# A change to a kernel

A Trainium2 kernel in Tile. Each change is traced through the code before it is run; then its result is given, and at the end why.

## The inputs

From the reference program:

~~~python
D_MODEL = 1024
BATCH = 1
SEQ = 1024
DEPTH = 1
GRID_W = 64
CTX_LEN = 256
EPS = 1e-6
N_MOD = 6
F_GROUPS = 8
F_GROUP_DIM = 128
F_WIDTH = F_GROUPS * F_GROUP_DIM
SSD_HEADS = 32
SSD_HEAD_DIM = 64
SSD_INNER = SSD_HEADS * SSD_HEAD_DIM
SSD_GROUPS = 4
SSD_HPG = SSD_HEADS // SSD_GROUPS
SSD_STATE = 128
SSD_BC = SSD_GROUPS * SSD_STATE
SSD_CONV = 3
SSD_CHUNK = 128
XBC_WIDTH = SSD_INNER + 2 * SSD_BC
D_FF = 2816
FFN_CONV = 3
IN_WIDTHS = (F_WIDTH, XBC_WIDTH, SSD_INNER, 2 * SSD_HEADS, D_MODEL, D_MODEL)
IN_TOTAL = F_WIDTH + XBC_WIDTH + SSD_INNER + 2 * SSD_HEADS + 2 * D_MODEL
kernel_name = "hybrid_fnet_ssd_convffn_dit_block"
_first_inputs = setup_inputs
_narrow_inputs = setup_inputs
~~~

The reference program's inputs, by name, type and shape:

~~~text
x: float32 [1, 1024, 1024]
c: float32 [1, 1024]
ctx: float32 [1, 256, 1024]
c_ctx: float32 [1024]
w_mod: float32 [1, 1024, 6144]
b_mod: float32 [1, 6144]
norm1_g: float32 [1, 1024]
w_in: float32 [1, 1024, 8256]
conv_ssd_w: float32 [1, 3, 3072]
conv_ssd_b: float32 [1, 3072]
dt_bias: float32 [1, 2, 32]
a_log: float32 [1, 2, 32]
d_skip: float32 [1, 32]
ssd_norm_g: float32 [1, 2048]
w_fa: float32 [1, 1024, 1024]
w_sb: float32 [1, 2048, 1024]
w_o: float32 [1, 1024, 1024]
norm2_g: float32 [1, 1024]
w_up: float32 [1, 1024, 5632]
conv_ffn_w: float32 [1, 3, 3, 5632]
conv_ffn_b: float32 [1, 5632]
w_down: float32 [1, 2816, 1024]
final_g: float32 [1024]
~~~

## The kernel

This version passes the check below. Parts that the changes do not touch are left out, as marked.

~~~python
import numpy as np
import concourse.bass as bass
import concourse.tile as tile
from concourse import mybir
F32 = mybir.dt.float32
F32R = mybir.dt.float32r
I32 = mybir.dt.int32
AF = mybir.ActivationFunctionType
ALU = mybir.AluOpType
PSUM = bass.MemoryType.PSUM
DRAM = bass.MemoryType.DRAM
D = 1024
T = 1024
TC = 256
KT = 8
EPS = 1e-6
HC = 1284
FD = 514
HS = 4160
NX = 24
NF = 44
def h4(ap):
    return ap.rearrange("p (h e) -> p h e", h=4)
def r32(ap):
    return ap.bitcast(F32)
class Block:
    def __init__(self, tc, a, outs=None, stop=99):
        self.tc, self.nc, self.a, self.stop = tc, tc.nc, a, stop
        self.dbg = outs or {}
    def split(self, src, hi, lo, eng=None):
        nc = self.nc
        nc.scalar.copy(out=hi, in_=src)
        (eng or nc.vector).tensor_tensor(out=lo, in0=src, in1=r32(hi), op=ALU.subtract)
    def mm3(self, out, wh, wl, xh, xl, start, stop):
        mm = self.nc.tensor.matmul
        mm(out, wh, xh, start=start, stop=False)
        mm(out, wh, xl, start=False, stop=False)
        mm(out, wl, xh, start=False, stop=stop)
    def ln_exp(self):
        self.tc.keep_in_program_order(self.nc.scalar.preload_act_table_set("natural_log_exp_and_others"))
    def rsqrt(self, vs, tmps, rs, refine=True):
        nc = self.nc
        for v, tmp in zip(vs, tmps):
            i = nc.scalar.activation(out=tmp, in_=v, func=AF.Ln)
            self.tc.keep_in_program_order(i)
        for tmp, r in zip(tmps, rs):
            i = nc.scalar.activation(out=r, in_=tmp, func=AF.Exp, scale=-0.5)
            self.tc.keep_in_program_order(i)
        for v, tmp, r in zip(vs, tmps, rs) if refine else ():
            self.newton(v, tmp, r)
    def newton(self, v, tmp, r):
        nc = self.nc
        nc.vector.tensor_tensor(out=tmp, in0=r, in1=r, op=ALU.mult)
        nc.vector.scalar_tensor_tensor(out=tmp, in0=tmp, scalar=-0.5, in1=v, op0=ALU.mult, op1=ALU.mult)
        nc.vector.scalar_tensor_tensor(out=r, in0=tmp, scalar=1.5, in1=r, op0=ALU.add, op1=ALU.mult)
    def run(self):
        tc = self.tc
        self.dram = tc.alloc_tile_pool(name="dram", bufs=1, space=DRAM)
        self.const = tc.alloc_tile_pool(name="const", bufs=1, side="left")
        self.wp = tc.alloc_tile_pool(name="wp", bufs=6, side="left")
        self.hs = tc.alloc_tile_pool(name="hs", bufs=6, side="left")
        self.wf = tc.alloc_tile_pool(name="wf", bufs=8, side="right")
        self.ps = tc.alloc_tile_pool(name="ps", bufs=8, space=PSUM)
        self.startup()
        self.fnet()
        self.wf.release()
        self.project()
        self.mixer()
        self.merge()
        self.ffn()
        for p in (self.wp, self.const, self.dram):
            p.release()
    def pool(self, name, bufs, side=None, space=None):
        kw = {"space": space} if space else {"side": side}
        return self.tc.alloc_tile_pool(name=name, bufs=bufs, reuse_waits="tile", **kw)
    def bank(self, name):
        return self.ps.tile([128, 512], F32, tag="b", name=name)
    def wslot(self, shape, dt, name):
        return self.wp.tile(shape, dt, tag="w", name=name)
    def load(self, out, src):
        return self.nc.sync.dma_start(out=out, in_=src)
    def startup(self):
        nc, a, const = self.nc, self.a, self.const
        mm = nc.tensor.matmul
        st = self.pool("st", 3, "right")
        cols = self.cols = const.tile([128, 128], F32, name="cols")
        self.load(cols, a["cols"])
        cc = const.tile([128, KT, 2], F32, name="cc")
        self.load(cc, a["cc"])
        ones = self.ones = const.tile([128, 128], F32, name="ones")
        nc.vector.memset(ones, 1.0)
        eps = self.eps = const.tile([128, 1], F32, name="eps")
        nc.vector.memset(eps, EPS)
        pin = self.tc.keep_in_program_order
        ident = self.ident = const.tile([128, 128], F32, name="ident")
        ctf = self.wslot([128, 128], F32, "ctf")
        self.load(ctf, a["ctab"])
        wfr = self.hs.tile([128, KT, 512], F32, tag="h", name="wfr")
        self.wc0 = self.hs.tile([128, KT, 2, 4, 65], F32R, tag="h", name="wc0")
        self.ws0 = self.hs.tile([128, KT, 2, 4, 64], F32R, tag="h", name="ws0")
        xt, wsc = [], []
        w2 = [self.hs.tile([128, 4, D], F32, tag="h", name="wsc") for _ in range(2)]
        def lw(k):
            wsc.append(w2[k // 4][:, k % 4])
            self.load(wsc[k], a["wmod"][k * 128:(k + 1) * 128, D:2 * D])
        def lf(i):
            self.load(wfr[:, 2 * i:2 * i + 2], a["wft"][0, 2 * i:2 * i + 2].rearrange("k p f -> p k f"))
        def lx(k):
            x = st.tile([128, T + 4], F32, tag="x", name="xt", bufs=KT)
            self.load(x, a["xct"][k][:, 0:T + 4])
            xt.append(x)
        wsh = self.wsh = []
        def ls(k):
            w = st.tile([128, D], F32, name="wsh", bufs=2) if k < 2 else self.wslot([128, D], F32, "wsh")
            self.load(w, a["wmod"][k * 128:(k + 1) * 128, 0:D])
            wsh.append(w)
        for f, n in ((lf, 4), (lw, KT), (ls, 2), (lx, KT)):
            for k in range(n):
                f(k)
        self.load(ident, a["ident"])
        ct = self.ct = self.wf.tile([128, 2, 128], F32R, name="ct", bufs=1)
        self.split(ctf, ct[:, 0], ct[:, 1])
        nc.gpsimd.memset(r32(self.ws0[:, :, :, :, 0:1]), 0.0)
        sc = self.sc = const.tile([128, KT, 2], F32, name="sc")
        nc.scalar.activation(out=sc, in_=cc, func=AF.Silu)
        hl = [self.wf_split(wfr[:, k]) for k in range(3)]
        macc = self.hs.tile([128, 4, D], F32, tag="h", name="macc")
        for k in range(KT):
            if k + 3 < KT:
                hl.append(self.wf_split(wfr[:, k + 3]))
            self.wf_mm(hl[k], self.wc0[:, k], self.ws0[:, k])
# ... lines 132 to 137 left out
            t = macc[:, 2 + k % 2 if k else 1]
            nc.scalar.activation(out=t, in_=wsc[k], func=AF.Copy, scale=sc[:, k, 1:2])
            if k:
                nc.gpsimd.tensor_tensor(out=macc[:, 1], in0=macc[:, 1], in1=t, op=ALU.add)
        g1 = self.g1 = const.tile([128, KT, 2], F32, name="g1")
        self.fronts, self.raws = [], []
        acc = st.tile([128, T], F32, tag="q", name="acc")
        for k in range(KT):
            sq = acc if k == 0 else st.tile([128, T], F32, tag="q", name="sq")
# ... lines 147 to 152 left out
        self.m01 = const.tile([128, 2, KT, 2], F32, name="m01")
        rstd = self.rstd = self.wf.tile([128, T], F32, name="rstd", bufs=1)
        tmp = st.tile([128, T], F32, tag="q", name="tmp")
# ... lines 156 to 176 left out
        def fold_in(k):
            x = xt[k]
            i = nc.vector.tensor_tensor(out=x[:, 0:T], in0=x[:, 0:T], in1=rstd, op=ALU.mult)
            if k % 2 == 0:
                shape = [128, 2, 512]
                fms.append(st.tile(shape, F32, tag="q", name="fm") if k < 6 else self.wslot(shape, F32, "fm"))
            f = nc.gpsimd.tensor_tensor(out=fms[k // 2][:, k % 2], in0=x[:, 0:512], in1=x[:, 1024:512:-1], op=ALU.subtract)
            pin(f)
            return i
        def fold_add(k):
            x = xt[k]
            return nc.vector.tensor_tensor(out=x[:, 0:513], in0=x[:, 0:513], in1=x[:, 1024:511:-1], op=ALU.add)
        fold = self.fold = [self.hs.tile([128, KT, FD], F32R, tag="h", name=f"fold{i}") for i in range(4)]
        def fold_g(k):
            x, g = xt[k], g1[:, k, 0:1]
            nc.scalar.activation(out=fold[0][:, k, 0:513], in_=x[:, 0:513], func=AF.Copy, scale=g)
            return nc.vector.scalar_tensor_tensor(out=fold[1][:, k, 0:513], in0=x[:, 0:513], scalar=g,
                                                  in1=r32(fold[0][:, k, 0:513]), op0=ALU.mult, op1=ALU.subtract)
        def fold_s(k):
            fm, g = fms[k // 2][:, k % 2], g1[:, k, 0:1]
            nc.scalar.activation(out=fm, in_=fm, func=AF.Copy, scale=g)
            hi = fold[2][:, k, 0:512]
            nc.scalar.copy(out=hi, in_=fm)
            f = nc.gpsimd.tensor_tensor(out=fold[3][:, k, 0:512], in0=fm, in1=r32(hi), op=ALU.subtract)
            pin(f)
# ... lines 202 to 211 left out
    def scale_cols(self, acc, j):
        nc = self.nc
        p = self.bank("pm")
        for n in range(KT):
            nc.tensor.matmul(p[:, 2 * n:2 * n + 2], acc[:, n * 128:(n + 1) * 128], self.ones[:, 0:2],
                             start=True, stop=True)
        m = self.m01[:, 1, :, j:j + 1]
        nc.vector.tensor_tensor(out=m, in0=p[:, 0:2 * KT].rearrange("p (k i) -> p k i", i=2)[:, :, 0:1],
                                in1=self.cols[:, KT:2 * KT].unsqueeze(2), op=ALU.add)
        nc.vector.scalar_tensor_tensor(out=self.g1[:, :, j:j + 1], in0=m, scalar=1.0,
                                       in1=self.cols[:, 48:56].unsqueeze(2), op0=ALU.add, op1=ALU.mult)
    def shift_mod(self, pm, k):
        for n in range(2):
            self.nc.tensor.matmul(pm[n][0:2, :], self.sc[:, k, :], self.wsh[k][:, n * 512:(n + 1) * 512],
                                  start=k == 0, stop=k == KT - 1)
    def shift_cols(self, mrow):
        nc = self.nc
        pt = self.bank("pt")
        for i in range(KT):
            nc.tensor.transpose(pt[:, 2 * i:2 * i + 2], mrow[0:2, i * 128:(i + 1) * 128], self.ident[0:2, 0:2])
        nc.vector.tensor_tensor(out=self.m01[:, 0], in0=pt[:, 0:2 * KT].rearrange("p (k j) -> p k j", k=KT),
                                in1=self.cols[:, 0:KT].unsqueeze(2).broadcast_to([128, KT, 2]), op=ALU.add)
    def wf_raw(self, k):
        raw = self.wslot([128, 512], F32, "wfr")
        self.load(raw, self.a["wft"][1, k])
        return raw
    def front(self, k):
        nc = self.nc
        if k + 2 < KT:
            self.raws.append(self.wf_raw(k + 2))
        wc = self.wf.tile([128, 2, 4, 65], F32R, tag="wc", name="wc", bufs=3)
        ws = self.wf.tile([128, 2, 4, 64], F32R, tag="ws", name="ws", bufs=8)
        nc.gpsimd.memset(r32(ws[:, :, :, 0:1]), 0.0)
        self.wf_mm(self.wf_split(self.raws[k]), wc, ws)
        self.fronts.append((wc, ws))
    def wf_split(self, raw, eng=None):
        hl = self.wslot([128, 2, 512], F32R, "wfhl")
        self.split(raw, hl[:, 0], hl[:, 1], eng)
        return hl
    def wf_mm(self, hl, wc, ws):
        pw = self.bank("pw")
        ct = self.ct
        for g in range(4):
            s = slice(g * 128, (g + 1) * 128)
            self.mm3(pw[:, s], hl[:, 0, s], hl[:, 1, s], ct[:, 0], ct[:, 1], True, True)
        pw = pw.rearrange("p (g c) -> p g c", g=4)
        self.split(pw[:, :, 0:65], wc[:, 0], wc[:, 1])
        self.split(pw[:, :, 65:128], ws[:, 0, :, 1:64], ws[:, 1, :, 1:64])
    def table(self, dst, src, n):
        t = self.wslot([128, FD], F32, "tab")
        self.load(t, src[:, n])
        self.split(t, dst[:, 0, n], dst[:, 1, n], self.nc.gpsimd)
    def fnet(self):
        nc, a = self.nc, self.a
        mm = nc.tensor.matmul
        p1 = self.pool("p1", 2, "right")
        alt = p1.tile([2, FD], F32, name="alt", bufs=1)
        self.load(alt, a["alt"])
        U, V = [], []
        u512 = p1.tile([2, 520], F32, name="u512", bufs=1)
        fold = self.fold
        def u_part(p, n, k, wc):
            s = slice(n * 128, min(n * 128 + 128, FD))
            self.mm3(p[0:s.stop - s.start, 0:260], fold[0][:, k, s], fold[1][:, k, s], wc[:, 0], wc[:, 1],
                     k == 0, k == KT - 1)
        def v_part(p, n, k, ws):
            s = slice(n * 128, n * 128 + 128)
            self.mm3(p[:, 0:256], fold[2][:, k, s], fold[3][:, k, s], ws[:, 0], ws[:, 1], k == 0, k == KT - 1)
        def u_out(p, n):
            pg = p[:, 0:260].rearrange("p (g c) -> p g c", g=4)
            um = [u[:, i, n, 0:256].rearrange("p (g c) -> p g c", g=4) for i in range(2)]
            self.split(pg[:, :, 0:64], um[0], um[1])
            ux = [u[:, i, n, 256:260].unsqueeze(2) for i in range(2)]
            self.split(pg[:, :, 64:65], ux[0], ux[1])
        def u4_out(p, hf):
            pg = p[0:2, 0:260].rearrange("p (g c) -> p g c", g=4)
            nc.vector.tensor_copy(out=u512[:, hf * 256:(hf + 1) * 256].rearrange("p (g c) -> p g c", g=4),
                                  in_=pg[:, :, 0:64])
            nc.vector.tensor_copy(out=u512[:, 512 + hf * 4:516 + hf * 4].unsqueeze(2), in_=pg[:, :, 64:65])
        for hf in range(2):
            u = p1.tile([128, 2, 4, 260], F32R, tag="uv", name="u", bufs=4)
            v = p1.tile([128, 2, 4, 256], F32R, tag="uv", name="v", bufs=4)
# ... lines 294 to 319 left out
            cosT = self.hs.tile([128, 2, 4, FD], F32R, tag="h", name="cosT")
            sinT = self.hs.tile([128, 2, 4, FD], F32R, tag="h", name="sinT")
# ... lines 322 to 343 left out
        e = self.hs.tile([128, 4, 2, FD], F32R, tag="h", name="e")
        o = self.hs.tile([128, 4, 2, FD], F32R, tag="h", name="o")
        e64 = p1.tile([8, FD], F32, name="e64", bufs=1)
        u64 = p1.tile([128, 2, 4, 8], F32R, name="u64", bufs=1)
        for hf in range(2):
# ... lines 349 to 372 left out
        rctx = p1.tile([128, TC], F32, name="rctx", bufs=1)
# ... lines 374 to 384 left out
        w64 = p1.tile([8, D], F32, name="w64", bufs=1)
        self.load(w64, a["w64"])
        self.bfd = self.dram.tile([KT, 128, T], F32, name="bfd")
        self.hl = [[self.hs.tile([128, 4, T], F32R, tag="h", name="hl") for _ in range(2)] for _ in range(2)]
        def prep(m):
            raw = self.wslot([128, 2, 512], F32, "war")
            self.load(raw, a["wfa"][m])
            sd = self.wslot([128, 2, 512], F32, "sd")
            nc.vector.tensor_tensor(out=sd[:, 0], in0=raw[:, 0], in1=raw[:, 1], op=ALU.add)
            nc.vector.tensor_tensor(out=sd[:, 1], in0=raw[:, 0], in1=raw[:, 1], op=ALU.subtract)
            wa = p1.tile([128, 2, 2, 512], F32R, tag="uv", name="wa", bufs=4)
            self.split(sd, wa[:, 0], wa[:, 1], nc.gpsimd)
            return wa[:, 0], wa[:, 1]
        nxt = prep(0)
        for m in range(KT):
# ... lines 400 to 412 left out
            osb = p1.tile([128, FD], F32, name="osb", bufs=1)
            bft = p1.tile([128, T], F32, tag="bft", name="bft")
# ... lines 415 to 426 left out
        self.hc = self.hs.tile([128, 2, KT, TC], F32R, tag="h", name="hc")
# ... lines 428 to 440 left out
    def modulate(self, k):
        nc = self.nc
        x = self.wslot([128, T], F32, "xr")
        self.load(x, self.a["xct"][k][:, 0:T])
        nc.vector.tensor_tensor(out=x, in0=x, in1=self.rstd, op=ALU.mult)
        nc.vector.tensor_scalar(out=x, in0=x, scalar1=self.g1[:, k, 0:1], scalar2=self.m01[:, 0, k, 0:1],
                                op0=ALU.mult, op1=ALU.add)
        self.split(x, self.hl[0][k // 4][:, k % 4], self.hl[1][k // 4][:, k % 4], nc.gpsimd)
    def chain(self, out, w, m, blk):
        wh, wl = w
        for k in range(KT):
            xh, xl = self.hcols(k, blk)
            self.mm3(out, wh[:, k, 0:m], wl[:, k, 0:m], xh, xl, k == 0, k == KT - 1)
    def hcols(self, k, blk):
        if blk == 2:
            return self.hc[:, 0, k], self.hc[:, 1, k]
        s = slice(blk * 512, blk * 512 + 512)
        return self.hl[0][k // 4][:, k % 4, s], self.hl[1][k // 4][:, k % 4, s]
    def weight(self, src, m=128, parts=1, raw=None):
        if raw is None:
            raw = self.wslot([128, KT, m], F32, "wraw")
        self.load(raw, src)
        wh = self.wslot([128, KT, m], F32R, "wh")
        wl = self.wslot([128, KT, m], F32R, "wl")
        for i in range(parts):
            s = slice(i * KT // parts, (i + 1) * KT // parts)
            self.split(raw[:, s], wh[:, s], wl[:, s], self.nc.gpsimd)
        return wh, wl
    def project(self):
# ... lines 470 to 472 left out
        self.bca = p2.tile([128, 160], F32, name="bca", bufs=1)
        self.load(self.bca, a["bca"])
        aneg = self.aneg = p2.tile([128, 64], F32, name="aneg", bufs=1)
        nc.scalar.activation(out=aneg, in_=self.bca[:, 64:128], func=AF.Exp)
        nc.vector.tensor_scalar_mul(aneg, aneg, -1.0)
        cw = self.cw = p2.tile([128, NX, 4], F32, name="cw", bufs=1)
        self.load(cw, a["cw"])
        nc.vector.tensor_scalar_mul(cw, cw, 0.5)
        self.sdg = p2.tile([128, 4, 8], F32, name="sdg", bufs=1)
        self.kk = sp.tile([128, 8, 32], F32, name="kk")
        self.wdec = sp.tile([128, 10, 64], F32, name="wdec")
        self.etot = sp.tile([128, 10, 64], F32, name="etot")
        self.qt = sp.tile([128, T], F32R, name="qt")
        self.xtd = dram.tile([8, 128, 10, 256], F32, name="xtd")
        self.btd = dram.tile([4, 128, 10, 128], F32, name="btd")
        self.csd = dram.tile([4, 8, 128, 2, 128], F32, name="csd")
        self.zd = dram.tile([16, 128, T], F32, name="zd")
        self.qtd = dram.tile([4, 2, 128, 512], F32, name="qtd")
# ... lines 491 to 500 left out
        for n, (kind, i) in enumerate(jobs):
            m = 64 if kind == "d" else 128
            nxt = self.weight(*src[jobs[n + 1][0]](jobs[n + 1][1])) if n + 1 < len(jobs) else None
            if kind == "z":
                z = p2.tile([128, T], F32, tag="z", name="z", bufs=2)
# ... lines 506 to 514 left out
            else:
                u = p2.tile([128, HC], F32, tag="s", name="u", bufs=6)
# ... lines 517 to 533 left out
        for _, f in posts:
            f()
        for _ in mods:
# ... lines 537 to 543 left out
    def post(self, kind, i, u):
# ... lines 545 to 551 left out
        c = p2.tile([128, HC], F32, tag="s", name="c", bufs=6)
# ... lines 553 to 558 left out
        t = p2.tile([128, HC], F32, tag="s", name="t", bufs=6)
# ... lines 560 to 566 left out
        if kind == "x":
            def f():
                if i % 2 == 0:
                    self.xtok = self.hs.tile([128, 10, 256], F32, tag="h", name="xtok")
                self.to_tok(t, self.xtok, (i % 2) * 128)
                if i % 2:
                    self.load(self.xtd[i // 2], self.xtok)
            return [(1, f)]
        def f():
            ct = self.keep.pop(i)
            btok = p2.tile([128, 10, 128], F32, name="btok", bufs=1)
            self.to_tok(t, btok, 0)
            self.load(self.btd[i], btok)
            sc = p2.tile([128, 8, 128], F32, name="sc", bufs=1)
            for q in range(2):
                p = self.bank("psc")
                for c in range(4):
                    s = slice((4 * q + c) * 128, (4 * q + c + 1) * 128)
                    mm(p[:, c * 128:(c + 1) * 128], t[:, s], ct[:, s], start=True, stop=True)
                nc.scalar.copy(out=sc[:, 4 * q:4 * q + 4].rearrange("p c l -> p (c l)"), in_=p)
            self.load(self.csd[i].rearrange("c p j l -> p c j l")[:, :, 1], sc)
            dg = p2.tile([128, T], F32, tag="z", name="dg", bufs=2)
            dg = dg.rearrange("p (c l) -> p c l", c=8)
            nc.gpsimd.tensor_tensor(out=dg, in0=sc, in1=self.ident.unsqueeze(1).broadcast_to([128, 8, 128]), op=ALU.mult)
            nc.vector.tensor_reduce(out=self.sdg[:, i], in_=dg, axis=mybir.AxisListType.X, op=ALU.add)
        return [(1, f)]
    def to_tok(self, v, dst, lo):
        nc = self.nc
        for c0, c1 in ((0, 4), (4, 8), (8, 10)):
            p = self.bank("ptr")
            for c in range(c0, c1):
                o = c * 128 + (2 if c >= 8 else 0)
                nc.tensor.transpose(p[:, (c - c0) * 128:(c - c0 + 1) * 128], v[:, o:o + 128], self.ident)
            w = c1 - c0
            eng = nc.scalar.copy if c0 else nc.vector.tensor_copy
            eng(out=dst[:, c0:c1, lo:lo + 128], in_=p[:, 0:w * 128].rearrange("p (c l) -> p c l", c=w))
    def dt_stage(self, raw):
        nc, a, p2 = self.nc, self.a, self.p2
        mm = nc.tensor.matmul
        S = [128, 10, 64]
        new = lambda name, tag="dt", bufs=5: p2.tile(S, F32, tag=tag, name=name, bufs=bufs)
# ... lines 608 to 640 left out
        def two():
            la, ln = st["la"], st["ln"]
            tri = p2.tile([128, 640], F32, tag="dt", name="tri", bufs=5)
# ... lines 644 to 663 left out
        def three():
            cum, ident = st["cum"], self.ident
            for c2 in range(2):
                qa = p2.tile([128, 640], F32R, tag="dt", name="qa", bufs=5)
                qa = qa[:, 0:512].rearrange("p (c d k h) -> p c d k h", c=4, d=2, k=2)
                for d in range(2):
                    self.split(half(cum, d)[:, 4 * c2:4 * c2 + 4], qa[:, :, d, 0], qa[:, :, d, 1])
                p = self.bank("pqt")
                for c in range(4):
                    nc.tensor.transpose(p[:, c * 128:(c + 1) * 128],
                                        r32(qa[:, c]).rearrange("p d k h -> p (d k h)"), ident)
                nc.scalar.copy(out=self.qt[:, c2 * 512:c2 * 512 + 512], in_=p)
        def rows(g, j):
            def f():
                src, ident = st["cum" if j else "q"], self.ident
                r = p2.tile([128, 640], F32R, tag="dt", name="r", bufs=5)
                r = r[:, 0:512].rearrange("p (d c k h) -> p d c k h", d=2, c=8, k=4)
                o = 2 if j == 0 else 0
                nc.gpsimd.memset(r32(r[:, :, :, 2 - o:4 - o]), 1.0)
                for d in range(2):
                    self.split(half(src, d)[:, 0:8, 8 * g:8 * g + 8], r[:, d, :, o], r[:, d, :, o + 1])
                def h():
                    p = self.bank("pqr")
                    for d in range(2):
                        for i in range(2):
                            nc.tensor.transpose(p[:, (2 * d + i) * 128:(2 * d + i + 1) * 128],
                                                r32(r[:, d, 4 * i:4 * i + 4]).rearrange("p c k h -> p (c k h)"), ident)
                    t = p2.tile([128, 512], F32, tag="z", name="qr", bufs=2)
                    nc.scalar.copy(out=t, in_=p)
                    self.load(self.qtd[g, j], t)
                return h
# ... lines 695 to 701 left out
    def mods(self):
        nc, a, p2 = self.nc, self.a, self.p2
        mm = nc.tensor.matmul
        self.mrd = self.dram.tile([1, D], F32, name="mrd")
        m234 = self.m234 = self.const.tile([128, 3, KT], F32, name="m234")
        for blk in (5, 2, 3, 4):
            for h in range(2):
                acc = p2.tile([128, 512], F32, name="macc")
                c0 = blk * D + h * 512
                for k in range(KT):
                    w = p2.tile([128, 512], F32, name="mw", bufs=2)
# ... lines 713 to 735 left out
        g2 = self.g2 = self.const.tile([128, KT], F32, name="g2")
# ... lines 737 to 739 left out
    def mixer(self):
        nc, a, dram = self.nc, self.a, self.dram
        self.ps.release()
        p3 = self.p3 = self.pool("p3", 2, "right")
        pa = self.pa = self.pool("pa", 1, space=PSUM)
        self.ysd = dram.tile([16, 128, T], F32, name="ysd")
        self.rsd = dram.tile([4, 128, T], F32, name="rsd")
        self.m1d = dram.tile([KT, 128, T], F32, name="m1d")
        self.sgd = dram.tile([KT, 128, T], F32, name="sgd")
        self.gsc = self.const.tile([128, 16], F32, name="gsc")
        nc.vector.tensor_scalar_mul(self.gsc, self.cols[:, 64:80], 0.5)
        self.mski = p3.tile([128, 128], I32, name="mski", bufs=1)
        self.load(self.mski, a["mski"])
        self.delta = p3.tile([128, 2, 4], F32, name="delta", bufs=1)
        self.load(self.delta, a["delta"])
        self.qtz = [p3.tile([128, 4, 512], F32R, name=f"qtz{i}", bufs=1) for i in range(2)]
# ... lines 756 to 760 left out
        def gate(upto):
            nonlocal done
            while done < min(upto, total):
                next(gates)
                done += 1
# ... lines 766 to 784 left out
        WHEN = (0, 0, 2, 2, 2, 1, 1, 1)
# ... lines 786 to 788 left out
        for q in range(64):
            u, c = divmod(q, 8)
            U = units[u]
# ... lines 792 to 822 left out
            if q == 58:
                box = self.hs.tile([128, 4, T], F32, tag="h", name="ybox")
# ... lines 825 to 839 left out
        box = self.hs.tile([128, 4, T], F32, tag="h", name="ybox")
# ... lines 841 to 845 left out
        for _ in gates:
# ... lines 847 to 852 left out
        tile = lambda name: self.pp.tile([128, 1024], F32, tag="u", name=name)
# ... lines 854 to 859 left out
        for _ in units[7].root:
# ... lines 861 to 864 left out
    def scaled(self, k, yh, yl, rs):
        for h in range(2):
            s = slice(h * 512, h * 512 + 512)
            y = self.k2([128, 512], F32, "ys")
            self.load(y, self.ysd[k][:, s])
            self.nc.vector.scalar_tensor_tensor(out=y, in0=y, scalar=self.gsc[:, k:k + 1], in1=rs[:, s],
                                                op0=ALU.mult, op1=ALU.mult)
            self.split(y, yh[:, s], yl[:, s])
    def wsplit(self, k, sw, early=False):
        w = self.wslot([128, 512], F32, "wsb")
        self.load(w, self.a["wsb"][k * 128:(k + 1) * 128, sw * 512:sw * 512 + 512])
        wl = self.wslot([128, 2, 512], F32R, "wsbs") if early else self.p4.tile([128, 2, 512], F32R, name="wsbs", bufs=4)
        self.split(w, wl[:, 0], wl[:, 1], self.nc.gpsimd)
        return wl
    def outer(self, acc, k, wl, yh, yl, ms=range(4), ends=(0, 15)):
        for m in ms:
            c = slice(m * 128, m * 128 + 128)
            for b in range(2):
                s = slice(b * 512, b * 512 + 512)
                self.mm3(acc[m][:, s], wl[:, 0, c], wl[:, 1, c], yh[:, s], yl[:, s], k == ends[0], k == ends[1])
    def pb(self, tag, name, bufs=1):
        return self.pa.tile([128, 512], F32, tag=tag, name=name, bufs=bufs)
    def k2(self, shape, dt, name):
        return self.p3.tile(shape, dt, tag="k2", name=name, bufs=18)
    def gates(self):
        nc, a = self.nc, self.a
        w = self.weight(a["wm"][40], parts=4)
        for n in range(16):
            i, j = divmod(n, 2)
            m = n + 1
            nxt = None
            if m < 16:
                raw = self.wslot([128, KT, 128], F32, "wraw")
                self.load(raw, a["wm"][40 + 8 * (m % 2) + m // 2])
                nxt = self.wslot([128, KT, 128], F32R, "wh"), self.wslot([128, KT, 128], F32R, "wl")
            for b in range(2):
                s = slice(b * 512, b * 512 + 512)
                p = self.pb("dense", "pg")
                for k in range(KT):
                    xh, xl = self.hcols(k, b)
                    self.mm3(p, w[0][:, k], w[1][:, k], xh, xl, k == 0, k == KT - 1)
                    if k % 2 and nxt:
                        s8 = slice(4 * b + k // 2, 4 * b + k // 2 + 1)
                        hi, lo = nxt[0][:, s8], nxt[1][:, s8]
                        q = nc.scalar.copy(out=hi, in_=raw[:, s8])
                        nc.gpsimd.tensor_tensor(out=lo, in0=raw[:, s8], in1=r32(hi), op=ALU.subtract)
                        self.tc.keep_in_program_order(q)
                    if k < KT - 1:
                        yield
                t = self.p3.tile([128, 512], F32, name="tg", bufs=2)
                nc.scalar.activation(out=t, in_=p, func=AF.Tanh, scale=0.5)
                if j == 0:
                    bf = self.p3.tile([128, 512], F32, name="bf", bufs=1)
                    self.load(bf, self.bfd[i][:, s])
                    nc.vector.scalar_tensor_tensor(out=t, in0=t, scalar=1.0, in1=bf, op0=ALU.add, op1=ALU.mult)
                self.load((self.m1d, self.sgd)[j][i][:, s], t)
                yield
            w = nxt
    def merge(self):
        nc, a = self.nc, self.a
        p4 = self.p4
        bank2 = lambda name: self.pp.tile([128, 1024], F32, tag="u", name=name)
        rs = {}
        def stream(k, sw):
            g = k // 4
            if (g > 1 or sw) and g not in rs:
                rs[g] = p4b.tile([128, T], F32, name="rs", bufs=4)
                self.load(rs[g], self.rsd[g])
            r = rs[g] if g in rs else self.rs01[g]
            y = p4.tile([128, T], F32, name="y", bufs=3)
            yh = p4.tile([128, T], F32R, name="yh", bufs=4)
# ... lines 936 to 938 left out
            yl = p4.tile([128, T], F32R, name="yl", bufs=4)
# ... lines 940 to 943 left out
        for sw in range(2):
# ... lines 945 to 947 left out
            for blk in [(k,) for k in ks[3:14]] + [(14, 15)] if sw == 0 else \
                    [tuple(ks[:2])] + [(k,) for k in ks[2:14]] + [tuple(ks[14:])]:
                if sw == 0 and blk[0] == 8:
# ... lines 951 to 953 left out
                    mg = [[mgp.tile([128, T], F32R, name=f"mg{i}_{m}") for m in range(KT)] for i in range(2)]
# ... lines 955 to 965 left out
                if 9 <= n < 13:
                    i = 4 * sw + len(gates)
                    m1 = p4b.tile([128, T], F32, tag="mt", name="m1", bufs=8)
                    self.tc.keep_in_program_order(self.load(m1, self.m1d[i]))
                    sg = p4b.tile([128, T], F32, tag="mt", name="sg", bufs=8)
# ... lines 971 to 981 left out
        self.h2 = [[h2p.tile([128, 4, T], F32R, name=f"h2_{i}{j}") for j in range(2)] for i in range(2)]
        p5 = self.pool("p5", 2, "left")
        self.latd = self.dram.tile([8, 128, D], F32, name="latd")
        self.p5, self.mgp = p5, mgp
        def untranspose(hf, pr, lats):
            p = bank2("ph")
            for j in range(2):
                for t in range(4):
                    o = t * 256 + j * 128
                    nc.tensor.transpose(p[:, o:o + 128], lats[2 * pr + j][:, t * 128:t * 128 + 128], self.ident)
            lt = p5.tile([128, 4, 256], F32, name="lt", bufs=1)
            nc.scalar.copy(out=lt, in_=p.rearrange("p (t n) -> p t n", t=4))
            self.load(self.latd[4 * hf:4 * hf + 4, :, pr * 256:pr * 256 + 256].rearrange("t p n -> p t n"), lt)
        def norm2(hf, acc, lats):
# ... lines 996 to 998 left out
            v = p5.tile([128, 512], F32, tag="sq", name="v", bufs=2)
            nc.vector.tensor_scalar(out=v, in0=p, scalar1=1.0 / D, scalar2=EPS, op0=ALU.mult, op1=ALU.add)
            tmp = p5.tile([128, 512], F32, tag="sq", name="vt", bufs=2)
            r = p5.tile([128, 512], F32, name="rs2", bufs=1)
# ... lines 1003 to 1020 left out
        def wo(n):
            return self.weight(a["wot"][n % KT] if n < 2 * KT else a["wup"][n - 2 * KT],
                               raw=p5.tile([128, KT, 128], F32, name="wor", bufs=3) if n > 1 else None)
        nxt = [wo(0), wo(1)]
        late = []
        for hf in range(2):
            s = slice(hf * 512, hf * 512 + 512)
            acc = p5.tile([128, 512], F32, name="ssq", bufs=1)
            lats = []
            for pr in range(4):
# ... lines 1031 to 1033 left out
                for j in range(2):
# ... lines 1035 to 1037 left out
                    lat = p5.tile([128, 512], F32, name="lat", bufs=10)
# ... lines 1039 to 1050 left out
                    for i in range(2) if both else [j]:
# ... lines 1052 to 1056 left out
                        sq = p5.tile([128, 512], F32, tag="sq", name="sq", bufs=2) if n else acc
# ... lines 1058 to 1065 left out
        self.nxt = nxt
    def ffn(self):
        nc, a = self.nc, self.a
        bank2 = lambda name: self.pp.tile([128, 1024], F32, tag="u", name=name)
        def chain(p, w, b, ks=range(KT)):
            s = slice(b * 512, b * 512 + 512)
            for k in ks:
                self.mm3(p[:, s], w[0][:, k], w[1][:, k], self.h2[0][k // 4][:, k % 4, s],
                         self.h2[1][k // 4][:, k % 4, s], k == 0, k == KT - 1)
        def conv(i, p):
            c = gt[i // 2] if i % 2 else p6.tile([128, T], F32, name="cg")
# ... lines 1077 to 1094 left out
        for _ in self.norm:
# ... lines 1096 to 1103 left out
        fw = gp.tile([128, NF, 10], F32, name="fw")
        self.load(fw, a["fw"])
        gt = [gp.tile([128, T], F32, name=f"g{i}") for i in range(NF // 2)]
        nxt = None
        for i in range(NF):
# ... lines 1109 to 1119 left out
            conv(i, ps[i])
        def pair(k, tg, wd, gh, eng):
            raw = self.wslot([128, D], F32, "wdr")
            self.load(raw, a["wdn"][k * 128:(k + 1) * 128, :])
            self.split(raw, *wd, eng)
            self.split(gt[k][:, tg * 512:tg * 512 + 512], gh[:, 0], gh[:, 1], nc.gpsimd)
            return k, wd, gh
# ... lines 1127 to 1131 left out
        m5 = p7.tile([128, D], F32, name="m5", bufs=1)
        self.load(m5, self.mrd.broadcast_to([128, D]))
        fg = p7.tile([128, D], F32, name="fg", bufs=1)
        self.load(fg, a["fg"])
        def stream(k, tg):
            wd = p7.tile([128, 2, D], F32R, name="wd", bufs=5)
            gh = p7.tile([128, 2, 512], F32R, name="gh", bufs=5)
            return pair(k, tg, (wd[:, 0], wd[:, 1]), gh, nc.vector)
        blocks = [(0, 1, 2)] + [(k,) for k in range(3, 18)] + [(18, 19, 20, 21)]
        for tg in range(2):
# ... lines 1142 to 1144 left out
            acc = [[pq.tile([128, 512], F32, tag="q", name="pd") for _ in range(2)] if tg else
# ... lines 1146 to 1155 left out
            for t in range(4):
# ... lines 1157 to 1159 left out
                o = p7.tile([128, D], F32, name="o", bufs=3)
                ss = p7.tile([128, 4], F32, name="ss", bufs=4)
# ... lines 1162 to 1185 left out
class Unit:
    def __init__(self, b, u):
        self.b, self.u = b, u
        self.root = None
        self.g, self.hf = u // 2, u % 2
        nc, a, p3 = b.nc, b.a, b.p3
        box = b.hs.tile([128, 4096], F32, tag="h", name="xb")
# ... lines 1193 to 1197 left out
        self.sel = p3.tile([128, 2, 256], F32R, name="sel", bufs=2)
        nc.gpsimd.tensor_copy(out=self.sel, in_=sraw)
        self.bd = [None, None]
        self.W, self.Y, self.ex = {}, {}, {}
        if self.hf == 0:
# ... lines 1203 to 1207 left out
            b.qtb = p3.tile([128, 2, 2, 128], F32, name="qtb", bufs=1)
            b.load(b.qtb.rearrange("p d i s -> p (d i s)"), b.qtd[self.g, 1])
            b.sqa = b.wslot([128, T], F32, "sqa")
        self.qta, self.qtb, self.sqa = b.qta, b.qtb, b.sqa
    def bc(self, t, c, d):
        o = d * 32 + 4 * self.u
        return t[:, c, o:o + 4].unsqueeze(2).broadcast_to([128, 4, 64])
    def state(self, c, d, nxt):
        return State(self, c, d, nxt)
    def entries(self):
        st = self.state
        self.eb, self.pre = {}, [None, None]
        return [[st(8, 0, 9), st(9, 1, 8)], [st(9, 0, 0), st(8, 1, 7)]] + [[st(c, 1, c - 1 if c > 1 else None)]
                                                                         for c in range(7, 0, -1)]
    def quad(self, qd):
        b = self.b
        nc = b.nc
        self.bd[qd] = [b.k2([128, 4, 128], F32R, "bd") for _ in range(2)]
        for d, bd in enumerate(self.bd[qd]):
            nc.gpsimd.tensor_tensor(out=bd, in0=self.qtb[:, d, qd].unsqueeze(1).broadcast_to([128, 4, 128]),
                                    in1=b.delta[:, self.hf].unsqueeze(2).broadcast_to([128, 4, 128]), op=ALU.mult)
    def front(self, c):
        b, u = self.b, self.u
        nc, p3 = b.nc, b.p3
        mm = nc.tensor.matmul
        qd, r = divmod(c, 4)
        cs = self.cs = p3.tile([128, 2, 128], F32, name="cs", bufs=4)
        b.load(cs, b.csd[self.g, c])
        if c % 2 == 0:
            ps = slice(c * 128, c * 128 + 256)
            self.ex[c // 2] = ex = [b.k2([128, 2, 256], F32, "ex") for _ in range(2)]
            for d in range(2):
                p = b.pb("misc", "pex")
                for t in range(2):
                    mm(p[:, t * 256:t * 256 + 256], self.sel[:, d, t * 128:t * 128 + 128], b.qt[:, ps],
                       start=True, stop=True)
                nc.scalar.activation(out=ex[d], in_=p.rearrange("p (t l) -> p t l", t=2), func=AF.Exp)
        pf, pg = b.pb("fg", "pf", 2), b.pb("fg", "pfg", 2)
        for p, d in ((pf, 0), (pg, 1)):
            mm(p, self.qta[:, r, d, qd], self.bd[qd][d].rearrange("p h l -> p (h l)"), start=True, stop=True)
        hv = lambda x: x.rearrange("p (h l) -> p h l", h=4)
        nc.vector.copy_predicated(out=hv(pf), mask=b.mski.unsqueeze(1).broadcast_to([128, 4, 128]), data=hv(pg))
        w = b.k2([128, 4, 128], F32, "w")
        nc.scalar.activation(out=w, in_=hv(pf), func=AF.Exp)
        self.W[c] = (w, cs)
    def mask(self, c):
        b, u = self.b, self.u
        nc = b.nc
        w, cs = self.W[c]
        nc.vector.tensor_tensor(out=w, in0=w, in1=cs[:, 1].unsqueeze(1).broadcast_to([128, 4, 128]), op=ALU.mult)
        kk = b.kk[:, c, 4 * u:4 * u + 4].unsqueeze(2).broadcast_to([128, 4, 128])
        nc.vector.copy_predicated(out=w, mask=b.ident.bitcast(I32).unsqueeze(1).broadcast_to([128, 4, 128]), data=kk)
    def off(self, c):
# ... lines 1261 to 1263 left out
        if c % 2 == 0:
            self.zt = b.k2([128, 2, 256], F32, "zt")
            b.load(self.zt, b.zd[2 * u:2 * u + 2, :, c * 128:c * 128 + 256].rearrange("t p l -> p t l"))
            self.yo = b.k2([128, 2, 256], F32, "yo")
        po = b.pb("off", "po")
        pov = po.rearrange("p (d t l) -> p d t l", d=2, t=2)
        for d, e in ((1, self.eb.pop(c)), (0, self.ef)):
            for t in range(2):
                nc.tensor.matmul(pov[:, d, t], e[:, t * 128:t * 128 + 128], cs[:, 0], start=True, stop=True)
        lo = (c % 2) * 128
        om = b.k2([128, 2, 2, 128], F32, "om")
        for d in (1, 0):
            nc.vector.tensor_tensor(out=om[:, d], in0=pov[:, d], in1=self.ex[c // 2][d][:, :, lo:lo + 128], op=ALU.mult)
        self.Y[c] = (om, self.zt, self.yo)
    def diag(self, c):
        b, xb = self.b, self.xb
        w = self.W.pop(c)[0]
        self.pd = b.pb("diag", "pd")
        for t in range(2):
            for j in range(2):
                h = 2 * t + j
                b.nc.tensor.matmul(self.pd[64 * j:64 * j + 64, t * 128:t * 128 + 128], xb[:, c, h * 64:h * 64 + 64],
                                   w[:, h], start=True, stop=True)
    def join(self, c):
        om = self.Y[c][0]
        self.b.nc.vector.tensor_tensor(out=om[:, 0], in0=om[:, 0], op=ALU.add,
                                       in1=self.pd[:, 0:256].rearrange("p (t l) -> p t l", t=2))
    def gate(self, c):
        nc = self.b.nc
        om, zt, yo = self.Y[c]
        lo = (c % 2) * 128
        y = om[:, 0]
        nc.gpsimd.tensor_tensor(out=y, in0=y, in1=om[:, 1], op=ALU.add)
        yz = yo[:, :, lo:lo + 128]
        nc.gpsimd.tensor_tensor(out=yz, in0=y, in1=zt[:, :, lo:lo + 128], op=ALU.mult)
    def post(self, c):
        b, u = self.b, self.u
        nc, p3 = b.nc, b.p3
        yo = self.Y.pop(c)[2]
        lo = (c % 2) * 128
        yz = yo[:, :, lo:lo + 128]
        s2 = p3.tile([128, 2, 128], F32, name="s2", bufs=1)
        nc.scalar.activation(out=s2, in_=yz, func=AF.Square)
        sq = self.sqa[:, c * 128:c * 128 + 128]
        if self.hf == 0:
            nc.gpsimd.tensor_tensor(out=sq, in0=s2[:, 0], in1=s2[:, 1], op=ALU.add)
        else:
            for t in range(2):
                nc.gpsimd.tensor_tensor(out=sq, in0=sq, in1=s2[:, t], op=ALU.add)
        if c % 2:
            b.load(b.ysd[2 * u:2 * u + 2, :, (c - 1) * 128:(c + 1) * 128].rearrange("t p l -> p t l"), yo)
    def norm(self, c, p=None):
        b = self.b
        nc = b.nc
        if self.hf == 1 and c % 4 == 3:
            last = p is not None
            p = b.pb("misc", "pn") if p is None else p
            hs = [slice(i * 512, i * 512 + 512) for i in range(2)]
            v = [self.sqa[:, s] for s in hs]
            nc.tensor.matmul(p, b.ones, v[c // 4], start=True, stop=True)
            nc.vector.tensor_scalar(out=v[c // 4], in0=p, scalar1=0.25 / 512, scalar2=EPS, op0=ALU.mult, op1=ALU.add)
            if c == 7:
                self.root = self.roots(last)
# ... lines 1327 to 1340 left out
class State:
    def __init__(self, unit, c, d, nxt):
        self.unit, self.c, self.d, self.nxt = unit, c, d, nxt
    def weigh(self):
        U, c, d = self.unit, self.c, self.d
        b = U.b
        nc = b.nc
        self.xw = b.p3.tile([128, 256], F32, name="xw", bufs=4)
        nc.vector.tensor_tensor(out=h4(self.xw), in0=h4(U.xb[:, c, 0:256]), in1=U.bc(b.wdec, c, d), op=ALU.mult)
    def mm(self):
        U = self.unit
        self.p = U.b.pb("st", "pst", 2)
        U.b.nc.tensor.matmul(self.p[:, 0:256], U.xb[:, self.c, 256:384], self.xw, start=True, stop=True)
    def rec(self):
        U, c, d, nxt = self.unit, self.c, self.d, self.nxt
        b = U.b
        nc = b.nc
        tile = lambda: b.p3.tile([128, 256], F32, tag="eb" if d else "ef", name="ent", bufs=11 if d else 4)
# ... lines 1359 to 1390 left out
    wf = w_in[:, :1024].reshape(KT, 128, 2, 4, 128)
# ... lines 1392 to 1431 left out
def kernel(**inputs):
    import concourse.bacc as bacc
    from concourse.bass_utils import run_bass_kernel_spmd
    arrays = {f"in_{n}": np.ascontiguousarray(v) for n, v in layouts(inputs).items()}
    nc = bacc.Bacc("TRN2", target_bir_lowering=False, num_devices=1, dynamic_dma_scratch_size=1024)
    a = {n[3:]: nc.dram_tensor(n, v.shape, mybir.dt.from_np(v.dtype), kind="ExternalInput").ap()
         for n, v in arrays.items()}
    a["out"] = nc.dram_tensor("out", (T, D), F32, kind="ExternalOutput").ap()
    with tile.TileContext(nc, schedule_with_timeline_sim=True) as tc:
        Block(tc, a).run()
    r = run_bass_kernel_spmd(nc, [arrays], core_ids=[0])
    return r.results[0]["out"].reshape(1, T, D)
~~~

## The check

Each version is built for the chip and then run in the instruction-level simulator with its race detector on. The run must end, and the outputs must be finite and agree with the reference within bounds. A version can fail by a data race, a semaphore race, a deadlock, NaN or inf, wrong values, a read of memory that it has not written, or a refusal by the build. The simulator fills memory that was never written with NaN and refuses most reads of bytes that still belong to an earlier tile. Tile gives a tile its slot at its first write; tiles of one tag take their slots in the order in which the code first writes them, while other ready work may be reordered; a deadlock over slots is found when the kernel is built.

## Change 1, to the kernel above

~~~diff
--- before.py
+++ after.py
@@ -93,7 +93,7 @@
         nc.vector.memset(eps, EPS)
         pin = self.tc.keep_in_program_order
         ident = self.ident = const.tile([128, 128], F32, name="ident")
-        ctf = self.wslot([128, 128], F32, "ctf")
+        ctf = self.ct = self.wf.tile([128, 128], F32, name="ct", bufs=1)
         self.load(ctf, a["ctab"])
         wfr = self.hs.tile([128, KT, 512], F32, tag="h", name="wfr")
         self.wc0 = self.hs.tile([128, KT, 2, 4, 65], F32R, tag="h", name="wc0")
@@ -118,17 +118,12 @@
             for k in range(n):
                 f(k)
         self.load(ident, a["ident"])
-        ct = self.ct = self.wf.tile([128, 2, 128], F32R, name="ct", bufs=1)
-        self.split(ctf, ct[:, 0], ct[:, 1])
         nc.gpsimd.memset(r32(self.ws0[:, :, :, :, 0:1]), 0.0)
         sc = self.sc = const.tile([128, KT, 2], F32, name="sc")
         nc.scalar.activation(out=sc, in_=cc, func=AF.Silu)
-        hl = [self.wf_split(wfr[:, k]) for k in range(3)]
         macc = self.hs.tile([128, 4, D], F32, tag="h", name="macc")
         for k in range(KT):
-            if k + 3 < KT:
-                hl.append(self.wf_split(wfr[:, k + 3]))
-            self.wf_mm(hl[k], self.wc0[:, k], self.ws0[:, k])
+            self.wf_mm(wfr[:, k], self.wc0[:, k], self.ws0[:, k])
             c = sc[:, k, 0:1]
             if k:
                 nc.vector.scalar_tensor_tensor(out=macc[:, 0], in0=wsc[k], scalar=c, in1=macc[:, 0],
@@ -242,18 +237,13 @@
         wc = self.wf.tile([128, 2, 4, 65], F32R, tag="wc", name="wc", bufs=3)
         ws = self.wf.tile([128, 2, 4, 64], F32R, tag="ws", name="ws", bufs=8)
         nc.gpsimd.memset(r32(ws[:, :, :, 0:1]), 0.0)
-        self.wf_mm(self.wf_split(self.raws[k]), wc, ws)
+        self.wf_mm(self.raws[k], wc, ws)
         self.fronts.append((wc, ws))
-    def wf_split(self, raw, eng=None):
-        hl = self.wslot([128, 2, 512], F32R, "wfhl")
-        self.split(raw, hl[:, 0], hl[:, 1], eng)
-        return hl
-    def wf_mm(self, hl, wc, ws):
+    def wf_mm(self, raw, wc, ws):
         pw = self.bank("pw")
-        ct = self.ct
         for g in range(4):
             s = slice(g * 128, (g + 1) * 128)
-            self.mm3(pw[:, s], hl[:, 0, s], hl[:, 1, s], ct[:, 0], ct[:, 1], True, True)
+            self.nc.tensor.matmul(pw[:, s], raw[:, s], self.ct, start=True, stop=True)
         pw = pw.rearrange("p (g c) -> p g c", g=4)
         self.split(pw[:, :, 0:65], wc[:, 0], wc[:, 1])
         self.split(pw[:, :, 65:128], ws[:, 0, :, 1:64], ws[:, 1, :, 1:64])
@@ -885,7 +875,7 @@
     def pb(self, tag, name, bufs=1):
         return self.pa.tile([128, 512], F32, tag=tag, name=name, bufs=bufs)
     def k2(self, shape, dt, name):
-        return self.p3.tile(shape, dt, tag="k2", name=name, bufs=18)
+        return self.p3.tile(shape, dt, tag="k2", name=name, bufs=14)
     def gates(self):
         nc, a = self.nc, self.a
         w = self.weight(a["wm"][40], parts=4)
@@ -903,8 +893,8 @@
                 for k in range(KT):
                     xh, xl = self.hcols(k, b)
                     self.mm3(p, w[0][:, k], w[1][:, k], xh, xl, k == 0, k == KT - 1)
-                    if k % 2 and nxt:
-                        s8 = slice(4 * b + k // 2, 4 * b + k // 2 + 1)
+                    if k % 4 == 3 and nxt:
+                        s8 = slice(4 * b + k // 4 * 2, 4 * b + k // 4 * 2 + 2)
                         hi, lo = nxt[0][:, s8], nxt[1][:, s8]
                         q = nc.scalar.copy(out=hi, in_=raw[:, s8])
                         nc.gpsimd.tensor_tensor(out=lo, in0=raw[:, s8], in1=r32(hi), op=ALU.subtract)
@@ -1224,8 +1214,9 @@
         nc = b.nc
         self.bd[qd] = [b.k2([128, 4, 128], F32R, "bd") for _ in range(2)]
         for d, bd in enumerate(self.bd[qd]):
-            nc.gpsimd.tensor_tensor(out=bd, in0=self.qtb[:, d, qd].unsqueeze(1).broadcast_to([128, 4, 128]),
-                                    in1=b.delta[:, self.hf].unsqueeze(2).broadcast_to([128, 4, 128]), op=ALU.mult)
+            for h in range(4):
+                nc.scalar.activation(out=bd[:, h], in_=self.qtb[:, d, qd], func=AF.Copy,
+                                     scale=b.delta[:, self.hf, h:h + 1])
     def front(self, c):
         b, u = self.b, self.u
         nc, p3 = b.nc, b.p3
@@ -1235,13 +1226,13 @@
         b.load(cs, b.csd[self.g, c])
         if c % 2 == 0:
             ps = slice(c * 128, c * 128 + 256)
-            self.ex[c // 2] = ex = [b.k2([128, 2, 256], F32, "ex") for _ in range(2)]
+            self.ex[c // 2] = ex = p3.tile([128, 2, 2, 256], F32, name="ex", bufs=2)
             for d in range(2):
                 p = b.pb("misc", "pex")
                 for t in range(2):
                     mm(p[:, t * 256:t * 256 + 256], self.sel[:, d, t * 128:t * 128 + 128], b.qt[:, ps],
                        start=True, stop=True)
-                nc.scalar.activation(out=ex[d], in_=p.rearrange("p (t l) -> p t l", t=2), func=AF.Exp)
+                nc.scalar.activation(out=ex[:, d], in_=p.rearrange("p (t l) -> p t l", t=2), func=AF.Exp)
         pf, pg = b.pb("fg", "pf", 2), b.pb("fg", "pfg", 2)
         for p, d in ((pf, 0), (pg, 1)):
             mm(p, self.qta[:, r, d, qd], self.bd[qd][d].rearrange("p h l -> p (h l)"), start=True, stop=True)
@@ -1272,8 +1263,7 @@
                 nc.tensor.matmul(pov[:, d, t], e[:, t * 128:t * 128 + 128], cs[:, 0], start=True, stop=True)
         lo = (c % 2) * 128
         om = b.k2([128, 2, 2, 128], F32, "om")
-        for d in (1, 0):
-            nc.vector.tensor_tensor(out=om[:, d], in0=pov[:, d], in1=self.ex[c // 2][d][:, :, lo:lo + 128], op=ALU.mult)
+        nc.vector.tensor_tensor(out=om, in0=pov, in1=self.ex[c // 2][:, :, :, lo:lo + 128], op=ALU.mult)
         self.Y[c] = (om, self.zt, self.yo)
     def diag(self, c):
         b, xb = self.b, self.xb
@@ -1300,18 +1290,17 @@
         b, u = self.b, self.u
         nc, p3 = b.nc, b.p3
         yo = self.Y.pop(c)[2]
-        lo = (c % 2) * 128
-        yz = yo[:, :, lo:lo + 128]
-        s2 = p3.tile([128, 2, 128], F32, name="s2", bufs=1)
-        nc.scalar.activation(out=s2, in_=yz, func=AF.Square)
-        sq = self.sqa[:, c * 128:c * 128 + 128]
+        if c % 2 == 0:
+            return
+        s2 = b.k2([128, 2, 256], F32, "s2")
+        nc.scalar.activation(out=s2, in_=yo, func=AF.Square)
+        sq = self.sqa[:, (c - 1) * 128:(c + 1) * 128]
         if self.hf == 0:
             nc.gpsimd.tensor_tensor(out=sq, in0=s2[:, 0], in1=s2[:, 1], op=ALU.add)
         else:
             for t in range(2):
                 nc.gpsimd.tensor_tensor(out=sq, in0=sq, in1=s2[:, t], op=ALU.add)
-        if c % 2:
-            b.load(b.ysd[2 * u:2 * u + 2, :, (c - 1) * 128:(c + 1) * 128].rearrange("t p l -> p t l"), yo)
+        b.load(b.ysd[2 * u:2 * u + 2, :, (c - 1) * 128:(c + 1) * 128].rearrange("t p l -> p t l"), yo)
     def norm(self, c, p=None):
         b = self.b
         nc = b.nc
~~~

### Trace

1. The hunks, in order.
 - `ctf` leaves `wp` tag "w" and becomes `self.ct` in `wf`, F32 `[128,128]`, bufs=1.
 - The F32R `ct`, its split and the `wf_split` prefetches go. `wf_mm` gets raw `wfr[:, k]`.
 - `front` passes `self.raws[k]`. `wf_split` is deleted. `wf_mm` issues one fp32 matmul per group instead of three F32R ones.
 - Tag "k2" goes from 18 to 14 slots.
 - `gates` splits weights two k-slices at a time, at k = 3 and 7.
 - `quad` builds `bd` by four ScalarE copies per d.
 - `ex` becomes one `[128,2,2,256]` tile, bufs=2, with its own tag.
 - `off` makes one multiply over both directions.
 - `post` returns at even c. At odd c it handles 256 columns, with `s2` in "k2".

2. Startup: who writes `self.ct`? `self.load(ctf, a["ctab"])` writes all 128 columns, and `ctf` and `self.ct` are the same object. The old split read the same full range, so the table has the right shape. The tile is 512 bytes against 1024 before, and the pool lives until `self.wf.release()` after `fnet`. The matmuls read it after the load, and Tile tracks that dependency.

3. Is the new matmul legal and right? `matmul(pw[:, s], raw[:, s], self.ct, start=True, stop=True)` takes F32 `[128,128]` stationary and F32 `[128,128]` moving into 128 fp32 columns. Both operands are F32, as in `scale_cols` and `shift_mod`. The old sum was raw_hi·ct_hi + raw_hi·ct_lo + raw_lo·ct_hi, which approximates raw·ct in the same orientation, so precision does not drop through a missing term. The bank is written for g = 0 (0..127), g = 1 (128..255) and g = 3 (384..511). Each start clears the whole bank's bits. The Trainium skill's PSUM page says that only bits are cleared, not data. Each group here is complete in one call on disjoint columns, so nothing later needs the cleared bits. The two splits after it read columns 0..64 and 65..127 of each group, all written.

4. Can longer raw lifetimes jam a pool? `wfr` in tag "h" was released after eight splits and is now released after eight matmul groups. The six "h" slots at that point are `wfr`, `wc0`, `ws0`, two `wsc` and `macc`. The first `fold` needs one of them back. The `wfr` readers need only `ct`, a "b" bank and the already allocated `wc0`/`ws0`, none of which waits for `fold`. In `front`, raw k, k+1 and k+2 may be held: three "w" slots, with no `wfhl` beside them. The old code held `wfhl` until those same matmuls, so demand on "w" falls. A hidden caller of `wf_split` or of `ct[:, 0]` would break the build; parts of startup and `fnet` are left out, and no printed call remains.

5. `gates`: for b=0, k=3 gives `s8` = 0..2 and k=7 gives 2..4. For b=1 the slices are 4..6 and 6..8. All eight k-slices of `nxt` are written once before `w = nxt`. At m = 16 `nxt` is None and is skipped. At k=7 the copy is issued before the tanh, with no yield skipped. The old slices were 4b+0, 1, 2 and 3, so coverage is the same.

6. `quad`: does each bd element have its writer? For d = 0, 1 and h = 0..3, `bd[:, h]` is `[128,128]`, the input `qtb[:, d, qd]` is `[128,128]`, and the scale `delta[:, hf, h:h+1]` is `[128,1]`. The old product was qtb[p,l]·delta[p,h]; the new one is the same element by element. Copy with a per-partition scale already runs in startup on `wsc`. The ScalarE writes F32R, as `split` does. The ScalarE page lists copy as filler in every set, so no other table is needed. All operands are in SBUF, and the pf matmul waits on all four writes through the tile.

7. `ex`: each d is written by its own Exp into `ex[:, d]`, two runs of 256. `off` reads `ex[:, :, :, lo:lo+128]`. For c even lo=0, for c odd lo=128; both lie inside 256. The product has shape `[128,2,2,128]` for `om`, `pov` and the slice. The free dims number three, and d and t have strides 512 and 256, so they would even merge. One input is PSUM and one SBUF, which respects the limit of one PSUM tensor input. `pov` is filled by four matmuls of 128 columns, all before the read.

8. Is `ex` with two slots enough? Pairs 0,1 then 2: `front(4)` needs pair 0 released, whose last reader is `off(1)`. Could `off(1)` depend on `front(4)`? It needs `cs`, `eb`, `ef`, bank "off" and a k2 slot for `om`. If `front(4)` comes first in code, its `w` precedes `om(1)` in tag "k2", but `w` comes from `pf`, not from `ex`. The third ex write holds bank "misc" while waiting, and `off(1)` does not use that bank. No cycle shows. Tag `cs`, four slots allocated each front and read in `off`, already bounds the useful lead to about four chunks. The order inside the q loop is left out.

9. k2 with 14 slots: what left it? The old `ex` took two slots per pair, so two live pairs made four: 18 − 4 = 14 for the rest, such as `bd`, `w`, `zt`, `yo`, `om`. Now `s2` joins, one slot at odd c. For a middle trip with a front lead of two: bd 2 to 4, w up to 3, om 2, zt 1 to 2, yo 2, s2 1, so 11 to 14. `s2` is written after both gates of the pair, so those `om` and `zt` have their last readers behind no further k2 tile, and `s2` itself is freed by Pool adds. A tight spot exists where two units overlap; the exact schedule and the `scaled` phase's hidden companions are left out, so no cycle can be shown.

10. Space in `p3`: k2 slots are 2048 bytes, so −4·2048 = −8192. `ex` adds 2·4096 = +8192. The old `s2` takes 1024 bytes away. The net falls by 1024 bytes.

11. `post`: at even c the pop and return leave `yo` alive through `Y[c+1]`, which holds the same `self.yo`. At c=1 the Square reads columns 0..255, written by `gate(0)` (0..127) and `gate(1)` (128..255). `sq` covers 0..255; at c=7 it covers 768..1023. For hf=0 it is written from `s2[:,0]+s2[:,1]`, and for hf=1 both t are added in. Those shapes are all `[128,256]`.

12. Does `norm` see complete squares? It acts at c=3 and c=7, odd, reading columns 0..511 and 512..1023. Posts 1 and 3 cover the first half, posts 5 and 7 the second. Since the old `norm(3)` also needed chunk 3 from `post(3)`, the order that served it serves this one. The in-place scaling of half 0 does not touch half 1, where `post(5)` writes. The `ysd` store is still made once per pair, after both gates.

13. Weighing: no race, unwritten read, bad shape or growth in space was found. The remaining risk is a slot deadlock in k2 or `ex`, which unseen ordering decides. The riskiest new access is the 256-column Square over `yo`, closed by `if c % 2 == 0: return` together with the shared `self.yo` set in `off`. The forecast is a pass.

Verdict before the run: it passes the check (chance of passing: 83 in 100).

### Result

The version passed the check. It also gave the right result on a Trainium2 chip.

## Why change 1 passed

A near version was refused by the build:

~~~text
ValueError: Not enough space for pool "p3" with 89.53125 kb per partition, max_allocated=0 in MemoryType.SB. There was 89.3125 kb per partition left
  Pool allocated at kernel.py:75
  line 1430, in kernel: Block(tc, a).run()
  line 72, in run: p.release()
~~~

From that version to this one:

~~~diff
--- before.py
+++ after.py
@@ -1293,5 +1293,5 @@
         if c % 2 == 0:
             return
-        s2 = p3.tile([128, 2, 256], F32, name="s2", bufs=1)
+        s2 = b.k2([128, 2, 256], F32, "s2")
         nc.scalar.activation(out=s2, in_=yo, func=AF.Square)
         sq = self.sqa[:, (c - 1) * 128:(c + 1) * 128]
~~~

The likeliest place to break was the space of pool `p3`; the rule, that a pool must fit what is left per partition, comes from the message. Against the passing kernel, `bufs=14` in `k2` gives back 4·2048 = 8192 bytes, and the new `ex`, `[128, 2, 2, 256]` F32 with `bufs=2`, takes 2·4096 = 8192. The two cancel, so `s2` decides.

The near version kept `s2` as its own tile, `p3.tile([128, 2, 256], F32, name="s2", bufs=1)`, 2048 bytes where the old `[128, 2, 128]` took 1024. The build asked for 89.53125 KiB with 89.3125 left, 224 bytes too many. The line `s2 = b.k2([128, 2, 256], F32, "s2")` puts those 2048 bytes into an existing slot of the same size. By these sums `p3` is then 87.53125 KiB, 1824 bytes under, and 1024 below the passing kernel's 88.53125.

The values hold too. `if c % 2 == 0: return` delays the Square until both halves of `yo` are written, and `Y[c+1]` keeps the same `yo`. No deadlock arose from `s2` sharing the 14 slots: the build and the chip run both ended well.

The trace in hindsight. The forecast was right. Step 10 decided the space question: −8192 + 8192 − 1024 is a net fall of 1024 bytes, so a pool that fitted still fits. It did not ask what a separate `s2` would cost, 2048 bytes, which is the near version's failure. One detail is false: step 3 lists the bank's writes for g = 0, 1 and 3 only, while `for g in range(4)` also writes g = 2, columns 256..383; its conclusion that every column read is written needs that write and holds with it. Step 8 rested on the unprinted order of the q loop and step 9 on the unprinted schedule, with its estimate of 11 to 14 slots; both left a slot deadlock open, and the result settles that none occurs. Step 4's doubt about an unseen caller of `wf_split` or reader of `ct[:, 0]` is settled by the successful build. Steps 11 and 12 also leaned on the unprinted call order of `gate`, `post` and `norm`.

To carry over. When a change widens a scratch tile and trades slots between tags of one nearly full pool, add bytes times `bufs` for every tag touched, and check whether the widened tile has its own tag or reuses a slot of equal size.
